# A change to a kernel

A Trainium2 kernel in Tile. Each change is traced through the code before it is run; then its result is given, and at the end why.

## The inputs

From the reference program:

~~~python
D_MODEL = 2048
BATCH = 1
SEQ = 256
DEPTH = 2
HEAD_DIM = 64
N_MIX_HEADS = D_MODEL // HEAD_DIM
A_HEADS = N_MIX_HEADS // 4
A_KV_HEADS = A_HEADS // 4
B_HEADS = N_MIX_HEADS // 4
C_HEADS = N_MIX_HEADS - A_HEADS - B_HEADS
C_KV_HEADS = C_HEADS // 4
A_W = A_HEADS * HEAD_DIM
A_KV_W = A_KV_HEADS * HEAD_DIM
B_W = B_HEADS * HEAD_DIM
C_W = C_HEADS * HEAD_DIM
C_KV_W = C_KV_HEADS * HEAD_DIM
MIX_WIDTH = A_W + B_W + C_W
IN_SIZES = [A_W, A_KV_W, A_KV_W, B_W, B_W, B_W, C_W, C_KV_W, C_KV_W]
IN_WIDTH = sum(IN_SIZES)
IN_SPLITS = [int(v) for v in np.cumsum(IN_SIZES)[:-1]]
WINDOW = 128
A_BLOCK = 128
T5_BUCKETS = 32
T5_MAX_DIST = 128
GRID_W = 64
NA_ROWS_MAX = 8
NA_COLS = 16
NA_QCOLS = 16
C_BLOCK = 128
ROPE_THETA = 10000.0
D_FF = 4 * D_MODEL
EPS = 1e-6
MASK_VALUE = -1e30
kernel_name = "hymba_style_hybrid_encoder"
_drawn_inputs = setup_inputs
def setup_inputs(seed: int = 0) -> dict:
    key = jax.random.key(seed)
    ks = jax.random.split(key, 16)
    f32 = jnp.float32
    def nrm(k, shape, scale):
        return jax.random.normal(k, shape, f32) * scale
    return {
        "x": nrm(ks[0], (BATCH, SEQ, D_MODEL), 1.0),
        "norm_mix": 1.0 + nrm(ks[1], (DEPTH, D_MODEL), 0.02),
        "w_in": nrm(ks[2], (DEPTH, D_MODEL, IN_WIDTH), D_MODEL ** -0.5),
        "a_sink": nrm(ks[3], (DEPTH, A_HEADS), 0.5),
        "t5_table": nrm(ks[4], (T5_BUCKETS, A_HEADS), 0.5),
        "b_rpb": nrm(ks[5], (DEPTH, B_HEADS, 2 * NA_ROWS_MAX - 1, 2 * NA_COLS - 1), 0.5),
        "c_q_gain": 1.0 + nrm(ks[6], (DEPTH, HEAD_DIM), 0.02),
        "c_k_gain": 1.0 + nrm(ks[7], (DEPTH, HEAD_DIM), 0.02),
        "out_gain_a": 1.0 + nrm(ks[8], (DEPTH, A_W), 0.02),
        "out_gain_b": 1.0 + nrm(ks[9], (DEPTH, B_W), 0.02),
        "out_gain_c": 1.0 + nrm(ks[10], (DEPTH, C_W), 0.02),
        "w_o": nrm(ks[11], (DEPTH, MIX_WIDTH, D_MODEL), MIX_WIDTH ** -0.5),
        "norm_mlp": 1.0 + nrm(ks[12], (DEPTH, D_MODEL), 0.02),
        "w_up": nrm(ks[13], (DEPTH, D_MODEL, D_FF), D_MODEL ** -0.5),
        "w_down": nrm(ks[14], (DEPTH, D_FF, D_MODEL), D_FF ** -0.5),
        "norm_final": 1.0 + nrm(ks[15], (D_MODEL,), 0.02),
    }
def setup_inputs(seed=0):
    import zlib
    import numpy as np
    out = dict(_drawn_inputs(seed))
    spreads = {}
    factors = {'a_sink': 8.0,
     'c_q_gain': 5.568,
     'c_k_gain': 5.201,
     'out_gain_a': 6.288,
     'out_gain_b': 6.2,
     'out_gain_c': 4.218,
     'norm_mlp': 3.061,
     'norm_final': 2.754}
    for name, (base, spread) in spreads.items():
        noise = np.random.default_rng([zlib.crc32(name.encode()), seed]).standard_normal(out[name].shape)
        drawn = base * np.exp(spread * noise) if base else spread * noise
        out[name] = __import__('jax').numpy.asarray(drawn.astype(out[name].dtype))
    for name, factor in factors.items():
        out[name] = (out[name] * factor).astype(out[name].dtype)
    return out
~~~

## The kernel

This version passes the check below. Parts that the changes do not touch are left out, as marked.

~~~python
from collections import deque
from contextlib import ExitStack, nullcontext
import numpy as np
import concourse.bass as bass
import concourse.tile as tile
from concourse import mybir
from concourse._compat import with_exitstack
from concourse.masks import make_identity
F32 = mybir.dt.float32
F32R = mybir.dt.float32r
AF = mybir.ActivationFunctionType
ALU = mybir.AluOpType
AX = mybir.AxisListType
P = 128
D = 2048
L = 2
NT = 2
# ... lines 18 to 20 left out
NKB = D // P
IN_CHUNKS = ("qa", "kva", "kvc", "qc0", "qc1", "vb", "b0", "b1")
OUT_ORDER = "ACB"
GROUP_BLOCKS = {"A": (0, 1), "B": (2, 3), "C": (4, 5, 6, 7)}
def f(ap):
    return ap.bitcast(F32)
@with_exitstack
# ... lines 28 to 36 stand in the diff
    sp = ctx.enter_context(tc.tile_pool(name="sp", bufs=1))
    pp = ctx.enter_context(tc.tile_pool(name="pp", bufs=1, space=bass.MemoryType.PSUM))
    drp = ctx.enter_context(tc.tile_pool(name="drp", bufs=1, space=bass.MemoryType.DRAM))
    uid = [0]
    def nm(s):
        uid[0] += 1
        return f"{s}_{uid[0]}"
    def big(dt, *shape):
# ... lines 45 to 50 stand in the diff
        return pp.tile([P, 512], F32, tag="bank", bufs=6, name=nm("mm"))
    def tr_bank():
        return pp.tile([P, 512], F32, tag="bank", bufs=6, name=nm("tr"))
    def score_banks():
        return pp.tile([P, 4, 256], F32, tag="S", bufs=1, name=nm("S"))
    ident = cp.tile([P, P], F32, name="ident")
    make_identity(nc, ident)
    gn = cp.tile([P, L, 3, NKB], F32, name="gn")
    x = cp.tile([P, NT, D], F32, name="x")
    cs = cp.tile([P, 320], F32, name="cs")
    cos_t = cs[:, 0:128].rearrange("p (t d) -> p t d", t=NT)
# ... lines 62 to 69 stand in the diff
    nc.vector.memset(zero1, 0.0)
    negsink = cp.tile([P, L, 8], F32, name="negsink")
    avec = drp.tile([8, 512], F32, name="avec")
    ctab, stab = {}, {}
    def load_x(c0, c1):
        nc.sync.dma_start(x[:, :, c0:c1], x_in[:, c0:c1].rearrange("(t p) d -> p t d", p=P))
    def setup_loads():
        nc.sync.dma_start(cs, cst)
        nc.sync.dma_start(rp, rowp.rearrange("p (l k) -> p l k", l=L))
    def setup_tables():
        nc.vector.tensor_scalar(negsink, rp[:, :, 0:8], -1.0, None, op0=ALU.mult)
        for l in range(L):
            nc.vector.tensor_scalar(rp[:, l, 8:72], rp[:, l, 8:72], 0.125, None, op0=ALU.mult)
            for which, off in (("q", 8), ("k", 72)):
                g = rp[:, l:l + 1, off:off + 64]
                c = cp.tile([P, NT, 64], F32, name=f"ctab_{which}{l}")
                s = cp.tile([P, NT, 64], F32, name=f"stab_{which}{l}")
                nc.vector.tensor_mul(c, cos_t, g.to_broadcast([P, NT, 64]))
                for a in range(4):
                    b = a ^ 1
                    nc.vector.tensor_mul(s[:, :, 16 * a:16 * a + 16], sin_t[:, :, 16 * a:16 * a + 16],
                                         g[:, :, 16 * b:16 * b + 16].to_broadcast([P, NT, 16]))
                ctab[which, l], stab[which, l] = c, s
    def setup_avec():
        t5x = cp.tile([33, 8], F32, name="t5x")
        nc.vector.memset(t5x[32:33, :], NEG)
        nc.sync.dma_start(t5x[0:32, :], t5)
        oh = dp.tile([33, 512], F32, tag="mid", bufs=6, name="oh")
        nc.sync.dma_start(oh, onehot)
        avs = dp.tile([8, 512], F32, tag="mid", bufs=6, name="avs")
        def mm():
            avp = tr_bank()
            nc.tensor.matmul(avp[0:8, :], t5x, oh, start=True, stop=True)
            nc.vector.tensor_copy(avs, avp[0:8, :])
            nc.sync.dma_start(avec, avs)
        add(mm, cost=0.9, delay=15.0)
    bgq = []
    flags = set()
# ... lines 108 to 119 left out
    def add(fn, cost, after=(), delay=0, front=False):
        p = Piece()
        p.fn, p.cost, p.after, p.delay, p.at, p.done = fn, cost, after, delay, cur[0], None
        bgq.insert(0 if front else len(bgq), p)
        return p
# ... lines 125 to 141 left out
    def need(flag):
        while flag not in flags:
            emit(bgq[0])
    def halves(rows):
        return rows.rearrange("p k (s c) -> p s k c", s=2)
    def hprep(key, gcol, j, hT, ss, done, fin_rs, queue=True):
# ... lines 148 to 153 left out
        def half(h):
            ps = tr_bank()
# ... lines 156 to 160 left out
            rows = big(F32R, 2, 512)
# ... lines 162 to 165 left out
            src = [ps[:, kk * 256:(kk + 1) * 256] for kk in range(2)]
# ... lines 167 to 182 left out
        add(p1, 0.45, after=(a,), delay=(0,))
    def mean_eps(ss, n_in, scale):
        tot = small(2)
        nc.vector.tensor_reduce(tot, ss.rearrange("p (t j) -> p t j", t=2), axis=AX.X, op=ALU.add)
        ms = small(2)
        nc.vector.tensor_scalar(ms, tot, scale, EPS, op0=ALU.mult, op1=ALU.add)
        return ms
    def rsqrt(ms, n):
        r = small(n)
        nc.gpsimd.tensor_tensor(r, ms, mhalf[:, 0:n], op=ALU.pow)
        return r
    def q_transposes(src, pr0, qT):
        ps = tr_bank()
# ... lines 196 to 200 left out
        for par in range(2):
            lo, hi = 64 * par, 64 * par + 64
            nc.scalar.copy(qT[0:64, par::2, :], psr[lo:hi, :, :])
        for par in range(2):
            lo, hi = 64 * par, 64 * par + 64
            nc.vector.tensor_sub(qT[64:128, par::2, :], psr[lo:hi, :, :], f(qT[0:64, par::2, :]))
    def k_transposes(src, pr0, npr, kh, kl):
        ps = tr_bank()
# ... lines 209 to 215 left out
        for rows, z, par in parts:
            nc.scalar.copy(kh[rows, par::2, :], z)
        for rows, z, par in parts:
            nc.vector.tensor_sub(kl[rows, par::2, :], z, f(kh[rows, par::2, :]))
    def v_split(ps, parts, t, r):
        src = [ps[:, c0:c0 + nh * 64].rearrange("p (h d) -> p h d", h=nh) for c0, nh, _ in parts]
        for s, (_, _, V) in zip(src, parts):
            nc.scalar.activation(V[:, t, :, 0, :], s, AF.Copy, scale=r)
        for s, (_, _, V) in zip(src, parts):
            nc.vector.scalar_tensor_tensor(V[:, t, :, 1, :], s, r, f(V[:, t, :, 0, :]),
                                           op0=ALU.mult, op1=ALU.subtract)
    def rope(raw, H, which, l, outs):
# ... lines 228 to 230 left out
        nc.scalar.activation(sq, flat, AF.Square, bias=zero1[:, 0:1])
# ... lines 232 to 240 left out
        t2 = big(F32, NT, H, 64)
        ct, st = ctab[which, l], stab[which, l]
        for t in range(NT):
            cb = ct[:, t:t + 1, :].to_broadcast([P, H, 64])
            nc.gpsimd.tensor_mul(t1[:, t, :, :], raw[:, t, :, :], cb)
            for a in range(4):
                b = a ^ 1
                sb = st[:, t:t + 1, 16 * a:16 * a + 16].to_broadcast([P, H, 16])
# ... lines 249 to 260 left out
        after = list(preps) + last_s[-1:]
# ... lines 262 to 265 left out
    def unit_scores(u):
        S = score_banks()
        for s in range(4):
            qh, kh, qb = u.slot(s)
# ... lines 270 to 277 left out
        if u.kind == "C":
            nc.vector.tensor_reduce(negm, S, axis=AX.X, op=ALU.max, negate=True)
            nc.vector.tensor_mul(negm, negm, u.rq)
            src = [S[:, s, :] for s in range(4)]
        else:
# ... lines 283 to 291 left out
            src = [p[:, s, :] for s in range(4)]
# ... lines 293 to 305 left out
    def unit_transp(u):
        u.ph = big(F32R, 2, 512)
        u.pl = big(F32R, 2, 512)
        for kb in range(2):
            ps = tr_bank()
# ... lines 311 to 315 left out
    def unit_pv(u):
        ps = tr_bank()
# ... lines 318 to 326 left out
        else:
            n = 0
            for kb in range(2):
                for pt in (u.ph, u.pl):
                    nc.tensor.matmul(ps, u.V[:, kb, u.kv, :, :], pt[:, kb, :], start=n == 0, stop=n == 3)
                    n += 1
        ot = dp.tile([64, 512], F32, tag="mid", bufs=6, name=nm("ot"))
        nc.scalar.copy(ot, ps[64:128, :])
        raw = u.raw()
        for par in range(2):
            rows = slice(64 * par, 64 * par + 64)
            if u.kind == "B":
                nc.vector.tensor_add(raw[rows, u.blk, :], ps[0:64, par * 256:(par + 1) * 256],
                                     ot[:, par * 256:(par + 1) * 256])
            else:
                pv = ps.rearrange("p (h c) -> p h c", h=4)
                ov = ot.rearrange("p (h c) -> p h c", h=4)
                nc.vector.tensor_add(raw[rows, :, u.qb * P:(u.qb + 1) * P], pv[0:64, par::2, :], ov[:, par::2, :])
        if u.last:
            add(lambda: u.finish(raw), 0.0, delay=2.6, front=True)
    def mix_prep(l, grp, blk, raw, mixT, sqacc, done):
        m = big(F32R, 2, 2, 256)
        mixT[blk] = m
        for kk in range(2):
            g = gn[:, l, 1, 2 * blk + kk:2 * blk + kk + 1]
            nc.scalar.activation(m[:, 0, kk, :], raw[:, kk, :], AF.Copy, scale=g)
            nc.vector.scalar_tensor_tensor(m[:, 1, kk, :], raw[:, kk, :], g, f(m[:, 0, kk, :]),
                                           op0=ALU.mult, op1=ALU.subtract)
        sq = mid(F32, 2, 256)
        nc.gpsimd.tensor_mul(sq, raw, raw)
        first = blk == GROUP_BLOCKS[grp][0]
        if first:
            acc = sp.tile([P, 256], F32, tag="sqacc", bufs=3, name=nm("sqacc"))
            sqacc[grp] = acc
            nc.gpsimd.tensor_add(acc, sq[:, 0, :], sq[:, 1, :])
        else:
            acc = sqacc[grp]
            for kk in range(2):
                nc.gpsimd.tensor_add(acc, acc, sq[:, kk, :])
        if blk == GROUP_BLOCKS[grp][-1]:
            add(lambda: mix_rs(l, grp, acc, done), 0.45, delay=D_SQ)
            flags.add(("mix", l, grp))
# ... lines 369 to 375 stand in the diff
        done["r" + grp] = rsqrt(ms, 2)
# ... lines 377 to 384 stand in the diff
            a = h_tile[i][:, int(part == "lh"), kk, t * P:(t + 1) * P]
            return nc.tensor.matmul(banks[t][:, 0:n], a, (wl if part == "hl" else wh)[:, i, :],
                                    start=first and i == 0 and part == "hh",
                                    stop=last and i == len(sub) - 1 and part == stop).ins
        if hook[0]:
# ... lines 390 to 401 left out
                    one(t, i, part)
    state = {}
    def layer_steps(l):
        st = {"hT": [None] * 8, "ss": small(8), "mixT": [None] * 8, "sqacc": {}, "rg": {}, "V": {}, "q": {}, "k": {}}
        state[l] = st
# ... lines 407 to 414 stand in the diff
            if name in ("b0", "b1"):
                qs = big(F32, NT, 512)
                for t in range(NT):
                    nc.scalar.activation(qs[:, t, :], banks[t], AF.Copy, scale=r[:, t:t + 1])
                qT, kh, kl = big(F32R, 4, 256), big(F32R, 4, 256), big(F32R, 4, 256)
                pq = add(lambda: q_transposes(qs, 0, qT), 0.45, delay=D_QK)
                i = int(name[1])
                pk = add(lambda: k_transposes(qs, 2, 2, kh, kl), 0.45, after=(pq,), delay=(2.6,))
                for u in range(2):
                    queue_unit(b_unit(l, st, 4 * i + 2 * u, qT, kh, kl), pq, pk)
            elif name == "vb":
                V = [big(F32R, NT, 4, 2, 64) for _ in range(2)]
                st["V"]["B"] = V
                for t in range(NT):
                    v_split(banks[t], [(0, 4, V[0]), (256, 4, V[1])], t, r[:, t:t + 1])
            elif name == "kvc":
                raw = mid(F32, NT, 4, 64)
                V = big(F32R, NT, 4, 2, 64)
                st["V"]["C"] = V
                for t in range(NT):
                    nc.scalar.activation(raw[:, t].rearrange("p h d -> p (h d)"), banks[t][:, 0:256], AF.Copy,
                                         scale=r[:, t:t + 1])
                    v_split(banks[t], [(256, 4, V)], t, r[:, t:t + 1])
                ks = mid(F32, NT, 256)
                def outs(t, a, b):
                    nc.gpsimd.tensor_add(ks[:, t, :].rearrange("p (h d) -> p h d", h=4), a, b)
                rope(raw, 4, "k", l, outs)
                kh, kl = big(F32R, 4, 256), big(F32R, 4, 256)
                st["k"]["C"] = (kh, kl)
                st["kC"] = add(lambda: k_transposes(ks, 0, 2, kh, kl), 0.45, delay=D_RK)
            elif name in ("qc0", "qc1"):
                raw = big(F32, NT, 8, 64)
                for t in range(NT):
                    nc.scalar.activation(raw[:, t].rearrange("p h d -> p (h d)"), banks[t], AF.Copy,
                                         scale=r[:, t:t + 1])
                qs = big(F32, NT, 512)
                def outs(t, a, b):
                    nc.gpsimd.tensor_add(qs[:, t, :].rearrange("p (h d) -> p h d", h=8), a, b)
                rq = rope(raw, 8, "q", l, outs)
# ... lines 454 to 471 left out
            else:
# ... lines 473 to 479 left out
                for g in range(2):
                    bias = bias_a(g)
# ... lines 482 to 484 left out
        for name in IN_CHUNKS:
# ... lines 486 to 489 left out
            box = {}
            for k in range(nst):
                src = w_in[l, ti]
                ti += 1
                def pre(k=k, nk=nk):
                    need((("mix", l), (k * nk + nk - 1) // 2))
                def mm(wh, wl, k=k, nk=nk, nst=nst, n=n, box=box, name=name):
                    if k == 0:
                        box["b"] = [mm_bank(), mm_bank()]
                    hts = [halves(st["hT"][(k * nk + i) // 2]) for i in range(nk)]
                    mode_b(box["b"], hts, wh, wl, [(k * nk + i) % 2 for i in range(nk)], k == 0, k == nst - 1, n)
                    if k == nst - 1:
                        proj_evac(name, box["b"])
                steps.append(Step(src, nk, n, pre, mm))
        st["hT2"], st["ss2"] = [None] * 8, small(8)
        i = 0
        for grp in OUT_ORDER:
            blks = GROUP_BLOCKS[grp]
            for j in range(4):
                box = {}
                for bi, blk in enumerate(blks):
                    src = w_o[l, i]
                    i += 1
                    def pre(grp=grp):
                        need(("mix", l, grp))
                    def mm(wh, wl, grp=grp, j=j, bi=bi, blk=blk, nb=len(blks), box=box):
                        if bi == 0:
                            box["b"] = [mm_bank(), mm_bank()]
                        mode_b(box["b"], [st["mixT"][blk]] * 2, wh, wl, [0, 1], bi == 0, bi == nb - 1)
                        if bi == nb - 1:
                            need(("mixr", l, grp))
                            r = st["rg"]["r" + grp]
                            for t in range(NT):
                                xs = x[:, t, j * 512:(j + 1) * 512]
                                nc.vector.scalar_tensor_tensor(xs, box["b"][t], r[:, t:t + 1], xs,
                                                               op0=ALU.mult, op1=ALU.add)
# ... lines 526 to 571 stand in the diff
                        if k == 0:
                            box["b"] = [mm_bank(), mm_bank()]
                            box["w"] = []
                        final = l == L - 1 and g == 7 and j == 3
                        hts = [uT[4 * g + k]] * 2
                        mode_b(box["b"], hts, wh, wl, [0, 1], k == 0, k == 3, blocks=(0,) if final else (0, 1))
                        box["w"].append((hts, wh, wl))
                        if k < 3:
# ... lines 580 to 587 stand in the diff
                            tail = [mm_bank(), mm_bank()]
                            for c in range(2):
                                cols = slice(c * 256, c * 256 + 256)
                                for i, (hts, vh, vl) in enumerate(box["w"]):
# ... lines 592 to 599 stand in the diff
                        evac(0)
# ... lines 601 to 612 stand in the diff
            hprep(l + 1, 0, j, st["hT"], st["ss"], ("mix", l + 1), st["rs_mix"])
        else:
            final_chunk(j)
    fin = {}
    def final_chunk(j):
        if not fin:
            fin["ss"] = small(9)
            fin["g"] = [big(F32, 1024) for _ in range(2)]
            for h in range(2):
                nc.sync.dma_start(fin["g"][h], gfin[:, h * 1024:(h + 1) * 1024])
        for t in range(NT):
            square(j, t)
            xs = x[:, t, j * 512:(j + 1) * 512]
            nc.gpsimd.tensor_mul(xs, xs, fin["g"][j // 2][:, (j % 2) * 512:(j % 2) * 512 + 512])
    def square(j, t):
        square_cols(t, j * 512, 512, fin["ss"][:, t * 4 + j:t * 4 + j + 1])
    def square_cols(t, c, n, acc):
        junk = mid(F32, 512)
        nc.scalar.activation(junk[:, 0:n], x[:, t, c:c + n], AF.Square, bias=zero1[:, 0:1], accum_out=acc)
    def final_block(t):
        if t == 0:
            square(3, t)
        tot = small(1)
        nc.vector.tensor_reduce(tot, fin["ss"][:, 4 * t:4 * t + 4 + t], axis=AX.X, op=ALU.add)
        ms = small(1)
        nc.vector.tensor_scalar(ms, tot, 1.0 / D, EPS, op0=ALU.mult, op1=ALU.add)
        r = rsqrt(ms, 1)
        o = out[t * P:(t + 1) * P, :]
        nc.scalar.activation(x[:, t, 1024:1536], x[:, t, 1024:1536], AF.Copy, scale=r)
        xs = x[:, t, 1536:2048]
        nc.vector.scalar_tensor_tensor(xs, xs, r, fin["g"][1][:, 512:1024], op0=ALU.mult, op1=ALU.mult)
        nc.scalar.dma_start(o[:, 1024:2048], x[:, t, 1024:2048])
# ... lines 645 to 661 stand in the diff
            if key not in st:
                st[key] = mid(F32, 2, 256)
            return st[key]
        u.raw = raw
        blk = kv + GROUP_BLOCKS[kind][0]
        u.finish = lambda r: mix_prep(l, kind, blk, r, st["mixT"], st["sqacc"], st["rg"])
        return u
    def b_unit(l, st, h0, qT, kh, kl):
        u = Unit()
        u.kind, u.l, u.qT, u.kh, u.kl = "B", l, qT, kh, kl
        hq = h0 % 4
# ... lines 673 to 686 stand in the diff
        blk = h0 // 4
        key = ("raw", "B", blk)
        u.blk = (h0 // 2) % 2
        u.last = u.blk == 1
        def raw():
            if key not in st:
                st[key] = mid(F32, 2, 256)
            return st[key]
        u.raw = raw
        u.V = st["V"]["B"][h0 // 4]
        u.finish = lambda r: mix_prep(l, "B", blk + GROUP_BLOCKS["B"][0], r, st["mixT"], st["sqacc"], st["rg"])
        return u
# ... lines 699 to 723 stand in the diff
    for _ in range(N_WARM):
        nc.tensor.matmul(wb, warm[:, 0:P], warm, start=True, stop=True)
    load_x(0, 256)
    nc.scalar.dma_start(gn, gains.rearrange("p (l k b) -> p l k b", l=L, k=3))
# ... lines 728 to 736 stand in the diff
        for _ in range(N_WARM - 2):
            last_pe[0] = nc.tensor.matmul(wb, warm[:, 0:P], warm, start=True, stop=True).ins
    with tc.issue_after(last_act[0]):
        split(0)
    ns = 1
    for i, s in enumerate(steps):
        while nl < min(len(steps), i + LOOK_LOAD):
            load(nl)
            nl += 1
        if s.pre:
            s.pre()
        if i < 8:
            def between(i=i):
                todo = [lambda: split(i + 1)] + [lambda: prep[(i + 1) // 2][0]((i + 1) % 2)] * (i < 7)
# ... lines 751 to 753 left out
                for j, t in ([((i - 1) // 2, (i - 1) % 2)] if i else []) + ([(3, 1)] if i == 7 else []):
                    with pinned():
                        prep[j][1](t)
                    last_act[0] = last_sq[0]
            hook[0] = between
            ns = i + 2
# ... lines 760 to 767 stand in the diff
        if i == 8:
            with tc.issue_after(last_lo[0]):
                setup_tables()
        tick()
def _bucket_onehot():
    rel = 255 - np.arange(512)
    n = np.abs(rel)
    nf = np.maximum(n, 1).astype(np.float32)
    large = 8 + (np.log(nf / np.float32(8)) / np.float32(np.log(16.0)) * np.float32(8) + np.float32(1e-5)).astype(np.int32)
    large = np.minimum(large, 15)
    b = np.where(rel > 0, 16, 0) + np.where(n < 8, n, large)
    b = np.where(n <= 128, b, 32)
    return (np.arange(33)[:, None] == b[None, :]).astype(np.float32)
def _consts():
    c = np.zeros((P, 320), np.float32)
    tok = np.arange(256)
    freqs = np.float32(10000.0) ** (-np.arange(0, 32, 2, dtype=np.float32) / np.float32(32))
    for t in range(NT):
        tk = tok[t * P:(t + 1) * P]
        for ax, pos in ((0, tk // 64), (1, tk % 64)):
            ang = pos.astype(np.float32)[:, None] * freqs[None, :]
            co, si = np.cos(ang.astype(np.float64)), np.sin(ang.astype(np.float64))
# ... lines 790 to 794 left out
    col = np.arange(P) % 64
    start = np.clip(col - 8, 0, 48)[:, None]
    key = 63 - np.arange(64)[None, :]
    c[:, 256:320] = np.where((key >= start) & (key < start + 16), 0.0, NEG)
    return c
def _in_columns():
    r = np.arange
    qa, ka, va, qb, kb, vb, qc, kc, vc = 0, 512, 640, 768, 1280, 1792, 2304, 3328, 3584
    cols = {
        "vb": r(vb, vb + 512),
        "b0": np.concatenate([r(qb, qb + 256), r(kb, kb + 256)]),
        "b1": np.concatenate([r(qb + 256, qb + 512), r(kb + 256, kb + 512)]),
        "kvc": r(kc, vc + 256),
        "qc0": r(qc, qc + 512),
        "qc1": r(qc + 512, qc + 1024),
        "qa": r(qa, qa + 512),
        "kva": r(ka, va + 128),
    }
    return [cols[n] for n in IN_CHUNKS]
# ... lines 814 to 819 stand in the diff
    o = {}
    o["x"] = a["x"].reshape(256, D)
    o["w_in"] = np.stack([np.concatenate([_pack(a["w_in"][l][:, c], 2 if len(c) == 512 else 4) for c in cols])
                          for l in range(L)])
    rows = {"A": 0, "B": 512, "C": 1024}
    width = {"A": 512, "B": 512, "C": 1024}
# ... lines 826 to 836 stand in the diff
    rowp = np.concatenate([a["a_sink"], a["c_q_gain"], a["c_k_gain"]], axis=1)
    o["rowp"] = np.broadcast_to(rowp.reshape(1, L * 136), (P, L * 136))
    o["t5"] = a["t5_table"]
    fl = a["b_rpb"][:, :, ::-1, ::-1]
    o["rpb"] = np.pad(fl, ((0, 0), (0, 0), (0, 0), (48, 48))).reshape(L * 8, 15 * 127)
    o["gfin"] = np.broadcast_to(a["norm_final"].reshape(1, D), (P, D))
    o["cst"] = _consts()
    o["onehot"] = _bucket_onehot()
    return {k: np.ascontiguousarray(v) for k, v in o.items()}
_ORDER = ["x", "w_in", "w_o", "w_up", "w_down", "gains", "rowp", "t5", "rpb", "gfin", "cst", "onehot"]
_OUTS = [((256, D), "float32")]
def _build(nc, packed):
    from concourse import mybir as _mybir
    args, arrays = [], {}
    for name in _ORDER:
        a = packed[name]
        arrays[f"in_{name}_dram"] = a
        args.append(nc.dram_tensor(f"in_{name}_dram", a.shape, _mybir.dt.from_np(a.dtype), kind="ExternalInput").ap())
    for i, (shape, dtype) in enumerate(_OUTS):
        dt = _mybir.dt.from_np(np.dtype(dtype))
        args.append(nc.dram_tensor(f"out_{i}_dram", shape, dt, kind="ExternalOutput").ap())
# ... lines 858 to 860 left out
def kernel(**inputs):
# ... lines 862 to 866 left out
    return r.results[0]["out_0_dram"].reshape(1, 256, D)
~~~

## The check

Each version is built for the chip and then run in the instruction-level simulator with its race detector on. The run must end, and the outputs must be finite and agree with the reference within bounds. A version can fail by a data race, a semaphore race, a deadlock, NaN or inf, wrong values, a read of memory that it has not written, or a refusal by the build. The simulator fills memory that was never written with NaN and refuses most reads of bytes that still belong to an earlier tile. Tile gives a tile its slot at its first write; tiles of one tag take their slots in the order in which the code first writes them, while other ready work may be reordered; a deadlock over slots is found when the kernel is built.

## Change 1, to the kernel above

~~~diff
--- before.py
+++ after.py
@@ -28,9 +28,9 @@
 def tile_trunk(ctx: ExitStack, tc: tile.TileContext, x_in, w_in, w_o, w_up, w_down,
                gains, rowp, t5, rpb, gfin, cst, onehot, out):
     nc = tc.nc
-    LOOK_LOAD, LOOK_SPLIT, BUDGET = 7, 2, 2.2
+    LOOK_LOAD, LOOK_SPLIT, LOOK_PREP, BUDGET = 7, 2, 5, 2.2
     N_WARM = 6
-    D_X, D_S, D_SS, D_T, D_PV, D_QK, D_RQ, D_RK, D_SQ = 6.0, 6.0, 7.0, 18.0, 6.0, 6.0, 24.0, 16.0, 6.0
+    D_X, D_S, D_SS, D_T, D_PV, D_QK, D_RQ, D_RK, D_SQ, D_R = 6.0, 6.0, 7.0, 18.0, 6.0, 6.0, 24.0, 16.0, 6.0, 4.0
     cp = ctx.enter_context(tc.tile_pool(name="cp", bufs=1))
     wp = ctx.enter_context(tc.tile_pool(name="wp", bufs=1))
     dp = ctx.enter_context(tc.tile_pool(name="dp", bufs=1))
@@ -45,6 +45,10 @@
         return dp.tile([P, *shape], dt, tag="big", bufs=24, name=nm("big"))
     def mid(dt, *shape):
         return dp.tile([P, *shape], dt, tag="mid", bufs=6, name=nm("mid"))
+    def side(*shape):
+        return sp.tile([P, 1024], F32, tag="side", bufs=4, name=nm("side"))
+    def spare(dt):
+        return wp.tile([P, 2, 512], dt, tag="spare", bufs=2, name=nm("spare"))
     def small(n):
         return sp.tile([P, n], F32, tag="small", bufs=24, name=nm("sm"))
     def mm_bank():
@@ -62,8 +66,9 @@
     sin_t = cs[:, 128:256].rearrange("p (t d) -> p t d", t=NT)
     mask_b = cs[:, 256:320]
     rp = cp.tile([P, L, 136], F32, name="rp")
-    ones = cp.tile([P, 64], F32, name="ones")
-    nc.vector.memset(ones, 1.0)
+    full = cp.tile([P, P], F32, name="full")
+    nc.vector.memset(full, 1.0)
+    rrow = cp.tile([P, 256], F32, name="rrow")
     mhalf = cp.tile([P, 16], F32, name="mhalf")
     nc.vector.memset(mhalf, -0.5)
     zero1 = cp.tile([P, 1], F32, name="zero1")
@@ -369,7 +374,7 @@
     def mix_rs(l, grp, acc, done):
         ps = tr_bank()
         for t in range(NT):
-            nc.tensor.matmul(ps[:, t * 64:(t + 1) * 64], acc[:, t * P:(t + 1) * P], ones, start=True, stop=True)
+            nc.tensor.matmul(ps[:, t * 64:(t + 1) * 64], acc[:, t * P:(t + 1) * P], full[:, 0:64], start=True, stop=True)
         ms = small(2)
         nc.vector.tensor_scalar(ms, ps[:, 0:128].rearrange("p (t c) -> p t c", t=2)[:, :, 0],
                                 1.0 / (256 * len(GROUP_BLOCKS[grp])), EPS, op0=ALU.mult, op1=ALU.add)
@@ -377,8 +382,9 @@
         flags.add(("mixr", l, grp))
     steps = []
     class Step:
-        def __init__(self, src, kk, n, pre, mm):
-            self.src, self.kk, self.n, self.pre, self.mm = src, kk, n, pre, mm
+        def __init__(self, src, kk, n, pre, mm, fourth=True, loads=None, prep=None, raw=None, post=None):
+            self.src, self.kk, self.n, self.pre, self.mm, self.fourth = src, kk, n, pre, mm, fourth
+            self.loads, self.prep, self.raw, self.post = loads or [], prep, raw, post
     def mode_b(banks, h_tile, wh, wl, sub, first, last, n=512, blocks=(0, 1)):
         def one(t, i, part):
             kk = sub[i]
@@ -407,8 +413,17 @@
         def rs_mix():
             st["r"] = rsqrt(mean_eps(st["ss"], 4, 1.0 / D), 2)
         def mlp_rs():
-            st["r2"] = small(2)
-            nc.vector.reciprocal(st["r2"], mean_eps(st["ss2"], 4, 1.0 / D))
+            r = rsqrt(mean_eps(st["ss2"], 4, 1.0 / D), 2)
+            def rows():
+                dg = mid(F32, 2, P)
+                for t in range(NT):
+                    nc.vector.tensor_scalar(dg[:, t, :], ident, r[:, t:t + 1], None, op0=ALU.mult)
+                ps = tr_bank()
+                for t in range(NT):
+                    nc.tensor.matmul(ps[:, t * P:(t + 1) * P], full, dg[:, t, :], start=True, stop=True)
+                nc.vector.tensor_copy(rrow, ps[:, 0:256])
+                flags.add(("rrow", l))
+            add(rows, 0.45, delay=D_R, front=True)
         st["rs_mix"] = rs_mix
         def proj_evac(name, banks):
             r = st["r"]
@@ -526,46 +541,66 @@
                             if grp == OUT_ORDER[-1]:
                                 hprep(l, 2, j, st["hT2"], st["ss2"], ("mlp", l), mlp_rs)
                     steps.append(Step(src, 2, 512, pre, mm))
-        uT = {}
+        uT, sT = {}, {}
         def up_steps(g):
-            for c in range(2):
-                fc = 2 * g + c
+            out_ = []
+            for q in range(4 * g, 4 * g + 4):
                 box = {}
-                for k in range(8):
-                    def pre(k=k):
-                        need((("mlp", l), k))
-                    def mm(wh, wl, k=k, c=c, fc=fc, box=box):
-                        if k == 0:
-                            box["b"] = [mm_bank() for _ in range(2 if c else 4)]
-                            if c:
-                                sb = score_banks().rearrange("p (b i) n -> p b (i n)", i=2)
-                                box["b"] += [sb[:, 0], sb[:, 1]]
-                        ht = st["hT2"][k]
-                        for kk in range(2):
-                            for fs in range(4):
-                                nc.tensor.matmul(box["b"][fs], wh[:, kk, fs * P:(fs + 1) * P], ht[:, kk, :],
-                                                 start=k == 0 and kk == 0, stop=False, skip_group_check=True)
-                        for kk in range(2):
-                            for fs in range(4):
-                                nc.tensor.matmul(box["b"][fs][:, 0:256], wl[:, kk, fs * P:(fs + 1) * P],
-                                                 ht[:, kk, 0:256],
-                                                 start=False, stop=k == 7 and kk == 1, skip_group_check=True)
-                        if k == 7:
-                            for b in range(2):
-                                a = mid(F32, 512)
-                                for i in range(2):
-                                    o, ai = box["b"][2 * b + i], a[:, i * 256:(i + 1) * 256]
-                                    nc.scalar.copy(ai, o[:, 256:512])
-                                    nc.vector.tensor_add(ai, ai, o[:, 0:256])
-                                nc.vector.scalar_tensor_tensor(a, a, 0.0, a, op0=ALU.max, op1=ALU.mult)
-                                u = big(F32R, 2, 2, 256)
-                                uf = u.rearrange("p s k c -> p s (k c)")
-                                nc.scalar.copy(uf[:, 0, :], a)
-                                nc.vector.tensor_sub(uf[:, 1, :], a, f(uf[:, 0, :]))
-                                uT[2 * fc + b] = u
-                    steps.append(Step(w_up[l, fc * 8 + k], 2, 512, pre, mm))
-        def down_steps(g):
-            for j in range(4):
+                def evac(q=q, box=box):
+                    need(("rrow", l))
+                    a = mid(F32, 2, 256)
+                    for i in range(2):
+                        nc.scalar.copy(a[:, i, :], box["b"][i][:, 256:512])
+                        nc.vector.tensor_add(a[:, i, :], a[:, i, :], box["b"][i][:, 0:256])
+                    nc.vector.scalar_tensor_tensor(
+                        a, a, 0.0, rrow.rearrange("p (o c) -> p o c", o=1).to_broadcast([P, 2, 256]),
+                        op0=ALU.max, op1=ALU.mult)
+                    nc.scalar.activation(a, a, AF.Square, bias=zero1[:, 0:1])
+                    u = big(F32R, 2, 2, 256)
+                    nc.scalar.copy(u[:, 0], a)
+                    nc.vector.tensor_sub(u[:, 1], a, f(u[:, 0]))
+                    uT[q] = u
+                    if q < 28:
+                        sums_of(q, a)
+                for s in range(4):
+                    def pre(s=s):
+                        need((("mlp", l), 2 * s + 1))
+                    def mm(wh, wl, s=s, q=q, box=box, evac=evac):
+                        if s == 0:
+                            box["b"] = [mm_bank(), mm_bank()]
+                        for kk in range(4):
+                            ht = st["hT2"][2 * s + kk // 2][:, kk % 2, :]
+                            for fs in range(2):
+                                nc.tensor.matmul(box["b"][fs], wh[:, kk, fs * P:(fs + 1) * P], ht,
+                                                 start=s == 0 and kk == 0, stop=False, skip_group_check=True)
+                        for kk in range(4):
+                            ht = st["hT2"][2 * s + kk // 2][:, kk % 2, :]
+                            for fs in range(2):
+                                nc.tensor.matmul(box["b"][fs][:, 0:256], wl[:, kk, fs * P:(fs + 1) * P], ht[:, 0:256],
+                                                 start=False, stop=s == 3 and kk == 3, skip_group_check=True)
+                        if s == 3 and q > 0:
+                            evac()
+                    out_.append(Step(w_up[l, q * 4 + s], 4, 256, pre, mm, fourth=g == 0,
+                                     post=evac if (q, s) == (1, 0) else None))
+            if g == 0:
+                out_[4].post, out_[3].post = first_evac(out_[3]), None
+            return out_
+        def first_evac(step):
+            return step.mm.__defaults__[-1]
+        def sums_of(q, a):
+            v = a.rearrange("p k (t c) -> p (k t) c", t=2)
+            sm = mid(F32, 4, P)
+            a11, a21, a12 = v[:, 0, :], v[:, 1, :], v[:, 2, :]
+            nc.vector.tensor_sub(sm[:, 0:2, :], v[:, 0:4:3, :], v[:, 1:2, :].to_broadcast([P, 2, P]))
+            nc.vector.scalar_tensor_tensor(sm[:, 2, :], sm[:, 1, :], -1.0, a11, op0=ALU.mult, op1=ALU.subtract)
+            nc.vector.scalar_tensor_tensor(sm[:, 3, :], sm[:, 2, :], -1.0, a12, op0=ALU.mult, op1=ALU.subtract)
+            t = big(F32R, 2, 4, P)
+            nc.scalar.copy(t[:, 0], sm)
+            nc.vector.tensor_sub(t[:, 1], sm, f(t[:, 0]))
+            sT[q] = t
+        def down_steps(g, js):
+            out_ = []
+            for j in js:
                 box = {}
                 for k in range(4):
                     def mm(wh, wl, j=j, k=k, box=box):
@@ -580,8 +615,7 @@
                             return
                         def evac(t):
                             xs = x[:, t, j * 512:(j + 1) * 512]
-                            nc.vector.scalar_tensor_tensor(xs, box["b"][t], st["r2"][:, t:t + 1], xs,
-                                                           op0=ALU.mult, op1=ALU.add)
+                            nc.vector.tensor_add(xs, xs, box["b"][t])
                         if final:
                             evac(0)
                             final_block(0)
@@ -592,8 +626,7 @@
                                     mode_b([None, tail[c]], hts, vh[:, :, cols], vl[:, :, cols], [0, 1],
                                            i == 0, i == 3, n=256, blocks=(1,))
                                 xs = x[:, 1, 1536 + c * 256:1792 + c * 256]
-                                nc.vector.scalar_tensor_tensor(xs, tail[c][:, 0:256], st["r2"][:, 1:2], xs,
-                                                               op0=ALU.mult, op1=ALU.add)
+                                nc.vector.tensor_add(xs, xs, tail[c][:, 0:256])
                                 square_cols(1, 1536 + c * 256, 256, fin["ss"][:, 7 + c:8 + c])
                             final_block(1)
                             return
@@ -601,12 +634,84 @@
                         evac(1)
                         if g == 7:
                             layer_end(l, j)
-                    steps.append(Step(w_down[l, (g * 4 + j) * 4 + k], 2, 512, None, mm))
-        up_steps(0)
-        for g in range(8):
-            if g < 7:
-                up_steps(g + 1)
-            down_steps(g)
+                    out_.append(Step(w_down[l, (g * 4 + j) * 4 + k], 2, 512, None, mm, fourth=g == 7))
+            return out_
+        def strassen_steps(g):
+            raw, t2, box = {}, {}, {}
+            def src(par, j, h):
+                return w_down[l, (g * 4 + 2 * par + j) * 4 + h] if False else w_down[l, g * 16 + (par * 2 + j) * 2 + h]
+            def left(name, q):
+                if name[0] == "A":
+                    t, kk = int(name[1]) - 1, int(name[2]) - 1
+                    return [uT[q][:, i, kk, t * P:(t + 1) * P] for i in range(2)]
+                return [sT[q][:, i, "3124".index(name[1]), :] for i in range(2)]
+            def evac(bank, t, j, sign):
+                xs = x[:, t, j * 512:(j + 1) * 512]
+                op = nc.vector.tensor_add if sign > 0 else nc.vector.tensor_sub
+                op(xs, xs, bank)
+            plan = [("P1", "A11", "a", True, (0, 0, 1)), ("P6", "S2", "a", False, (1, 0, 1)),
+                    ("P7", "S3", "d", True, (1, 1, -1)), ("P5", "S1", "a", False, (1, 1, -1)),
+                    ("P3", "S4", "a", False, (0, 1, -1)), ("P2", "A12", "b", True, (0, 0, 1)),
+                    ("P4", "A22", "d", False, (1, 0, 1))]
+            out_ = []
+            for name, lf, bk, fresh, dst in plan:
+                for h in range(2):
+                    def mm(wh, wl, name=name, lf=lf, bk=bk, fresh=fresh, dst=dst, h=h):
+                        if (name, h) == ("P1", 0):
+                            pair = score_banks().rearrange("p (b i) n -> p b (i n)", i=2)
+                            box["a"], box["d"] = pair[:, 0], pair[:, 1]
+                        if (name, h) == ("P2", 0):
+                            box["b"] = mm_bank()
+                        o = box[bk]
+                        for i in range(2):
+                            a_h, a_l = left(lf, 2 * h + i + 4 * g)
+                            nc.tensor.matmul(o, a_h, wh[:, i, :], start=fresh and h == 0 and i == 0, stop=False,
+                                             skip_group_check=True)
+                            nc.tensor.matmul(o, a_h, wl[:, i, :], start=False, stop=False, skip_group_check=True)
+                            nc.tensor.matmul(o, a_l, wh[:, i, :], start=False, stop=h == 1 and i == 1,
+                                             skip_group_check=True)
+                        if h == 1:
+                            evac(o, *dst)
+                    loads, prep, get = [], None, None
+                    if name == "P1":
+                        loads = [(("B11", h), src(0, 0, h), spare)]
+                        get = lambda h=h: raw["B11", h]
+                    elif name == "P6":
+                        loads = [(("B12", h), src(0, 1, h), None), (("B22", h), src(1, 1, h), None)]
+                        def prep(h=h):
+                            nc.vector.tensor_add(raw["B11", h], raw["B11", h], raw["B12", h])
+                            t2[h] = big(F32, 2, 512)
+                            nc.vector.tensor_add(t2[h], raw["B22", h], raw["B11", h])
+                        get = lambda h=h: t2[h]
+                    elif name == "P7":
+                        def prep(h=h):
+                            nc.vector.tensor_add(raw["B12", h], raw["B12", h], raw["B22", h])
+                        get = lambda h=h: raw["B12", h]
+                    elif name == "P5":
+                        get = lambda h=h: raw["B11", h]
+                    elif name == "P3":
+                        get = lambda h=h: raw["B22", h]
+                    elif name == "P2":
+                        loads = [(("B21", h), src(1, 0, h), None)]
+                        get = lambda h=h: raw["B21", h]
+                    else:
+                        def prep(h=h):
+                            nc.vector.tensor_add(t2[h], raw["B21", h], t2[h])
+                        get = lambda h=h: t2[h]
+                    stp = Step(None, 2, 512, None, mm, fourth=False, prep=prep, raw=get,
+                               loads=[(raw, k, v, w) for k, v, w in loads])
+                    out_.append(stp)
+            return out_
+        steps.extend(up_steps(0))
+        for g in range(7):
+            ss = down_steps(g, (2, 3)) + up_steps(g + 1)
+            hs = strassen_steps(g)
+            order = [0, 0]
+            for p_ in range(7):
+                order += [1, 0, 1] + ([0, 0] + [0] * (p_ in (1, 3, 5)) if p_ < 6 else [])
+            assert order.count(0) == len(ss) and order.count(1) == len(hs), (order.count(0), order.count(1))
+            steps.extend(hs.pop(0) if o else ss.pop(0) for o in order)
+        steps.extend(down_steps(7, range(4)))
     def layer_end(l, j):
         if l + 1 < L:
             st = state[l + 1]
@@ -645,17 +750,20 @@
         nc.vector.tensor_scalar(x[:, t, 0:1024], x[:, t, 0:1024], r, None, op0=ALU.mult)
         nc.sync.dma_start(o[:, 0:1024], x[:, t, 0:1024])
     def bias_a(kv):
-        tb = sp.tile([P, 4, 384], F32, tag="bias", bufs=2, name=nm("biasA"))
-        nc.sync.dma_start(tb, bass.AP(tensor=avec.tensor, offset=avec.offset + kv * 4 * 512,
-                                        ap=[[1, P], [512, 4], [1, 384]]))
-        return tb
+        pair = []
+        for h in range(2):
+            tb = side()[:, 0:768].rearrange("p (h k) -> p h k", h=2)
+            nc.sync.dma_start(tb, bass.AP(tensor=avec.tensor, offset=avec.offset + (kv * 4 + 2 * h) * 512,
+                                          ap=[[1, P], [512, 2], [1, 384]]))
+            pair.append(tb)
+        return pair
     def g_unit(l, st, kind, kv, qb, qT, kh, kl, V, bias=None, rq=None):
         u = Unit()
         u.rq = rq
         u.kind, u.l, u.kv, u.qb, u.qT, u.kh, u.kl, u.V = kind, l, kv, qb, qT, kh, kl, V
         u.slot = lambda s: (s, kv, qb)
         u.col = lambda s: s
-        u.bias = lambda b: bias[:, 2 * b:2 * b + 2, qb * P:qb * P + 256][:, :, ::-1]
+        u.bias = lambda b: bias[b][:, :, qb * P:qb * P + 256][:, :, ::-1]
         u.last = qb == 1
         key = ("raw", kind, kv)
         def raw():
@@ -673,14 +781,14 @@
         u.slot = lambda s: (hq + s % 2, hq + s % 2, s // 2)
         u.col = lambda s: (s % 2) * 2 + s // 2
         u.vh = [hq, hq + 1]
-        tb = sp.tile([P, 2, 6 * 127], F32, tag="bias", bufs=2, name=nm("biasB"))
-        for rr in range(2):
-            off = ((l * 8 + h0) * 15 + rr + 4) * 127
-            nc.sync.dma_start(tb[64 * rr:64 * rr + 64, :, 0:699], bass.AP(
-                tensor=rpb.tensor, offset=rpb.offset + off, ap=[[1, 64], [15 * 127, 2], [1, 699]]))
         tc_ = big(F32, 2, 6, 64)
         for h in range(2):
-            nc.gpsimd.tensor_add(tc_[:, h], tb[:, h].rearrange("p (a b) -> p a b", b=127)[:, :, 0:64],
+            tb = side()
+            for rr in range(2):
+                off = ((l * 8 + h0 + h) * 15 + rr + 4) * 127
+                nc.sync.dma_start(tb[64 * rr:64 * rr + 64, 0:699], bass.AP(
+                    tensor=rpb.tensor, offset=rpb.offset + off, ap=[[1, 64], [1, 699]]))
+            nc.gpsimd.tensor_add(tc_[:, h], tb[:, 0:762].rearrange("p (a b) -> p a b", b=127)[:, :, 0:64],
                                  mask_b.rearrange("p (o d) -> p o d", o=1).to_broadcast([P, 6, 64]))
         tf = tc_.rearrange("p h a b -> p h (a b)")
         u.bias = lambda b: tf[:, :, b * P:b * P + 256][:, :, ::-1]
@@ -699,25 +807,36 @@
     for l in range(L):
         layer_steps(l)
     raw_t, hi_t, lo_t = {}, {}, {}
+    fourth = [0]
     def load(i, halves=False):
         s = steps[i]
-        w = wp.tile([P, s.kk, s.n], F32, tag="wraw", bufs=6, name=nm("wraw"))
+        for d, key, src, make in s.loads:
+            w = spare(F32) if make else side().rearrange("p (k n) -> p k n", k=2)
+            nc.sync.dma_start(w, src.rearrange("p (k n) -> p k n", k=2))
+            d[key] = w
+        if s.src is None:
+            return
+        w = wp.tile([P, s.kk, s.n], F32, tag="wraw", bufs=5, name=nm("wraw"))
         src = s.src.rearrange("p (k n) -> p k n", k=s.kk)
         for part in ([slice(0, 1), slice(1, 2)] if halves else [slice(0, s.kk)]):
             nc.sync.dma_start(w[:, part], src[:, part])
         raw_t[i] = w
     def split(i):
         s = steps[i]
-        w = raw_t.pop(i)
-        h = wp.tile([P, s.kk, s.n], F32R, tag="whi", bufs=4, name=nm("whi"))
-        lo = wp.tile([P, s.kk, s.n], F32R, tag="wlo", bufs=4, name=nm("wlo"))
+        w = s.raw() if s.raw else raw_t.pop(i)
+        fourth[0] += s.fourth
+        if s.fourth and fourth[0] % 4 == 0:
+            h, lo = [spare(F32R).rearrange("p k n -> p (k n)").rearrange("p (k n) -> p k n", k=s.kk) for _ in range(2)]
+        else:
+            h = wp.tile([P, s.kk, s.n], F32R, tag="whi", bufs=3, name=nm("whi"))
+            lo = wp.tile([P, s.kk, s.n], F32R, tag="wlo", bufs=3, name=nm("wlo"))
         for part in ([slice(0, 1), slice(1, 2)] if i < 1 else [slice(0, s.kk)]):
             act = nc.scalar.copy(h[:, part], w[:, part]).ins
             last_lo[0] = nc.vector.tensor_sub(lo[:, part], w[:, part], f(h[:, part])).ins
         last_act[0] = act
         hi_t[i], lo_t[i] = h, lo
     st0 = state[0]
-    nl = ns = 0
+    nl = ns = npr = 0
     warm = cp.tile([P, 512], F32R, name="warm")
     nc.vector.memset(f(warm), 0.0)
     wb = mm_bank()
@@ -728,9 +847,9 @@
     load(0, halves=True)
     for i in range(1, 8):
         load_x(i * 256, (i + 1) * 256)
-        if i < 6:
+        if i < 5:
             load(i)
-    nl = 6
+    nl = 5
     prep = [hprep(0, 0, j, st0["hT"], st0["ss"], ("mix", 0), st0["rs_mix"], queue=False) for j in range(4)]
     prep[0][0](0)
     with tc.issue_after(last_pe[0]):
@@ -760,8 +879,14 @@
         while ns < min(len(steps), i + LOOK_SPLIT):
             split(ns)
             ns += 1
+        while npr < min(len(steps), i + LOOK_PREP):
+            if steps[npr].prep:
+                steps[npr].prep()
+            npr += 1
         s.mm(hi_t.pop(i), lo_t.pop(i))
         hook[0] = None
+        if s.post:
+            s.post()
         if i == 2:
             setup_loads()
             setup_avec()
@@ -814,6 +939,13 @@
 def _pack(w, nk):
     K, n = w.shape
     return w.reshape(K // (P * nk), nk, P, n).transpose(0, 2, 1, 3).reshape(K // (P * nk), P, nk * n)
+def _pack_down(w, g):
+    plain = [_pack(w[:, j * 512:(j + 1) * 512], 2) for j in range(4)]
+    if g < 7:
+        b = w.reshape(8, P, D)
+        plain[0:2] = [np.stack([b[[4 * h + par, 4 * h + par + 2], :, j * 512:(j + 1) * 512].transpose(1, 0, 2).reshape(P, 1024)
+                                for j in range(2) for h in range(2)]) for par in range(2)]
+    return np.concatenate(plain)
 def _pack_inputs(inp):
     a = {k: np.asarray(v) for k, v in inp.items()}
     cols = _in_columns()
@@ -826,11 +958,10 @@
     o["w_o"] = np.stack([np.concatenate([
         _pack(a["w_o"][l][rows[g]:rows[g] + width[g], j * 512:(j + 1) * 512], 2)
         for g in OUT_ORDER for j in range(4)]) for l in range(L)])
-    o["w_up"] = np.stack([np.concatenate([_pack(a["w_up"][l][:, j * 512:(j + 1) * 512], 2) for j in range(16)])
+    o["w_up"] = np.stack([np.concatenate([_pack(a["w_up"][l][:, q * 256:(q + 1) * 256], 4) for q in range(32)])
                           for l in range(L)])
-    o["w_down"] = np.stack([np.concatenate([
-        _pack(a["w_down"][l][g * 1024:(g + 1) * 1024, j * 512:(j + 1) * 512], 2)
-        for g in range(8) for j in range(4)]) for l in range(L)])
+    o["w_down"] = np.stack([np.concatenate([_pack_down(a["w_down"][l][g * 1024:(g + 1) * 1024], g) for g in range(8)])
+                            for l in range(L)])
     og = np.concatenate([a["out_gain_a"], a["out_gain_b"], a["out_gain_c"]], axis=1)
     gains = np.stack([a["norm_mix"], og, a["norm_mlp"]], axis=1)
     o["gains"] = gains.reshape(L, 3, NKB, P).transpose(3, 0, 1, 2).reshape(P, L * 3 * NKB)
~~~

### Trace

1. Hunks in order.
 - Constants `LOOK_PREP`, `D_R`.
 - New tags `side` (4 slots × 4096 B) and `spare` (2 × 4096 B).
 - `ones` becomes `full`; new `rrow`.
 - `mix_rs` reads `full[:, 0:64]`.
 - `Step` gains `fourth, loads, prep, raw, post`.
 - `mlp_rs` builds `rrow` through a diagonal matmul.
 - `up_steps` uses 256-column chunks with evacuation one step late for q=0, and writes `uT`, `sT`.
 - `down_steps` takes `js` and drops the `r2` scale.
 - New `strassen_steps` (tag `S`, one bank, `side`, `spare`, `big`) and an interleaving `order`.
 - `bias_a` and `b_unit` move to `side`.
 - `load`/`split` use the new tags: `wraw` 6→5, `whi`/`wlo` 4→3.
 - The main loop gains prep and post; the host packing changes.

2. Space, since the code looks full. Bytes per partition: `big` 24·4096=98304, `mid` 12288, `wraw` 20480, `whi`+`wlo` 24576, `spare` 8192, `side` 16384, `sqacc` 3072, `x` 16384. Running sum: 199680. Then gn 384, cs 1280, ident 512, rp 1088, full 512, rrow 1024, the eight rope tables 4096, warm 2048: 210624. `small` at 64 B padded ×24 is 1536, negsink 64, mhalf 64, zero1 32, t5x 32: 212352. The Trainium skill's SBUF page leaves about 208 KiB, 212992 B, usable. The printed tiles fit by a few hundred bytes; any tile in the left-out lines is not counted.

3. Row scale. The matmul of `full` with `dg` gives out[m, n] = sum over k of diag[k, n] = r[n] on every partition, so `rrow` holds r per token. `a = max(a,0)*r`, then Square gives relu²·r². The old code multiplied by 1/ms after the down projection, and r² = 1/ms. `evac` calls `need(("rrow", l))` before reading it. Values agree.

4. Does the product scheme compute A·B? `v` is indexed 2k+t: v0=A11, v1=A21, v2=A12, v3=A22. `sm` holds A11−A21, A22−A21, A21−A22−A11, A11+A22−A21−A12, matching `"3124"`.
 - Bank a: after P1 it is A11B11, added to C11. After P6 it adds (A21−A22−A11)(B11+B12+B22), going to C21. After P5 it adds (A22−A21)(B11+B12), subtracted from C22. After P3 it adds S4·B22, subtracted from C12.
 - Bank d: P7 (A11−A21)(B12+B22) is subtracted from C22; then P4 adds A22·(all four B) and goes to C21.
 - C21 collects B11: A21; B12: 0; B22: 0; B21: A22. C12 collects B12: A11 and B22: A12. C22 collects B12: A21 and B22: A22.
 The algebra holds.

5. Does a prep overwrite `B11` before P1 has split it? In `order`, P1 sits at offsets 2 and 4, P6 at 7 and 9. Step j is split at i=j−1 and prepped at i=j−4. P1's splits are at 1 and 3, P6's preps at 3 and 5, and the split loop stands above the prep loop. The T1 update comes after both readers, and P5's split (offsets 18, 20, so i=17, 19) reads it later. The counts are 24 zeros (8 down + 16 up) and 14 ones, so the assertion holds.

6. `side`: P6's loads take four slots for B12 and B22; B21's loads at i=23 and 25 follow P7's splits at 12 and 14, the last readers of B12. Slots are free by then, and B21 is released at P4's preps, i=31 and 33, before the next group's loads at 39.

7. `spare` has two slots and two users. `load` does `w = spare(F32)` for B11 of P1 (h=0 and h=1). `split` does `h, lo = [spare(F32R)... for _ in range(2)]` when `s.fourth and fourth[0] % 4 == 0`. Can both want it at once?
 - Layer 0 step count before the up steps: seven input chunks of 512 columns at 8 steps and `kva` (256 columns, nk=4) at 4 give 60; the output projection gives 8 blocks × 4 = 32. Total 92, all with `fourth=True`.
 - `up_steps(0)` has 16 steps with `fourth=g == 0`, true. Up step u has count 93+u, so u = 3, 7, 11, 15 take both spare slots (96, 100, 104, 108).

8. Place these around base, the index just after `up_steps(0)`. P1 h=0 is step base+2, h=1 is base+4. `while nl < min(len(steps), i + LOOK_LOAD)` with 7 loads step j at i=j−6: B11 h=0 at i=base−4, B11 h=1 at i=base−2. Up step u=15 is step base−1; with `LOOK_SPLIT` 2 it is split at i=base−2. In that same iteration the load loop comes first. The spare first writes therefore run: u=11's h and lo, B11 h=0, B11 h=1, then u=15's h and lo.

9. When are the B11 tiles released? Their readers are P1's split, P6's prep (`raw["B11", h]` is also rewritten in place) and P5's split, `get = lambda h=h: raw["B11", h]`, at steps base+18 and base+20. Until then both spare slots are held, so u=15's `nc.scalar.copy(h...)` has no slot.

10. Could P5's split run ahead of u=15? Its `h` is a `whi` tile, and that tag has 3 slots first written in code order. Steps base, base+1, base+2, base+3 need only uT[0], uT[1], uT[0..1], uT[2], so those could go through. Step base+4, P1 h=1, needs `left("A11", 2*1+1)` = uT[3]; base+5 is the down step k=3, again uT[3]. uT[3] comes from `evac` of q=3, called in u=15's mm at s=3. That mm needs the h and lo that have no slot. Steps base+4 to base+6 hold the three `whi` slots, so base+18's `whi` never gets one. The cycle closes: u=15's split → B11 release → P5's split → `whi` slots → P1 h=1's matmul → uT[3] → u=15's matmul. No reordering of other work breaks it, since both tags are filled in code order.

11. Remaining places. In groups 1 to 6 `up_steps(g+1)` has `fourth` false, so `spare` serves only B11: the next group's B11 loads at offsets 34 and 36 follow P5's splits. Layer 1 repeats the conflict, with counts 217+u and u=15 giving 232. `_pack_down` places blocks 4h+par and 4h+par+2 as the two i rows; `uT[2h+i]` parity par is k block 2(2h+i)+par, the same blocks. The two-dimension side DMAs stay inside 762 columns; the columns 699–761 they leave unwritten are outside the [6,64] read, whose last column is 5·127+63=698.

12. Weighing: arithmetic, bias layout and packing hold, and the printed space fits narrowly. The slot cycle on `spare` in layer 0 is independent of schedule and is met before any result exists. The forecast is that the build finds a deadlock over slots at the last up step of group 0.

Verdict before the run: it deadlocks (chance of passing: 7 in 100).

### Result

The version deadlocked.

~~~text
DeadlockException: Deadlock detected!
Tile side_835_4239 (needed by I-4240, InstDMACopy from kernel.py::815) is waiting for a slot of tag 'side' of pool 'sp' (bufs=4); all of that tag's slots are held by side_760_3831, side_761_3833, side_768_3864, side_769_3866.
Tile spare_746_3752 (needed by I-3754, InstTensorCopy from kernel.py::834) is waiting for a slot of tag 'spare' of pool 'wp' (bufs=2); all of that tag's slots are held by spare_737_3704, spare_745_3750.
Tile wraw_787_3953 (needed by I-3954, InstDMACopy from kernel.py::822) is waiting for a slot of tag 'wraw' of pool 'wp' (bufs=5); all of that tag's slots are held by wraw_724_3621, wraw_764_3851, wraw_773_3887, wraw_776_3900, wraw_780_3923.
If the tiles on a line above must be live at the same time, raise bufs= for their tag or give some of them another tag.
  line 996, in kernel: arrays = _build(nc, _pack_inputs(inputs))
  line 989, in _build: with tile.TileContext(nc) as tc:
~~~

## Trying a fix

Steps 8 and 9 hold, and the cycle of step 10 stands: `spare_746_3752` is the `h` of the last up step of group 0 in layer 0, written by the copy at line 834. Both slots are held by `spare_737_3704` and `spare_745_3750`, the two B11 loads. The `side` and `wraw` lines follow from this. The last up step must leave `spare` alone.

~~~diff
--- before.py
+++ after.py
@@ -581,5 +581,5 @@
                         if s == 3 and q > 0:
                             evac()
-                    out_.append(Step(w_up[l, q * 4 + s], 4, 256, pre, mm, fourth=g == 0,
+                    out_.append(Step(w_up[l, q * 4 + s], 4, 256, pre, mm, fourth=q < 3,
                                      post=evac if (q, s) == (1, 0) else None))
             if g == 0:
~~~

The last four up steps now split into `whi` and `wlo`, whose three slots cover a lookahead of two. The final `spare` pair before B11 belongs to u=11 and is freed by its own matmul. Four fewer counts per layer keep the multiples of four aligned, so layer 1 is cured too. `big` peaks near 22 of 24 in the groups, and no space is added. Left-out lines, the narrow SBUF total and values never yet run remain the risk. Chance of passing: 77 in 100.

The patched version passed the check.

The check passed, so no second deadlock hid behind the first. The patch cures the fault; it was not run on a chip. One step per layer, u=15, gives up its `spare` pair. The forecast's "The last four up steps now split into `whi` and `wlo`" changes only u=15; u=12 to 14 did so before. The layer 1 repeat was not tested alone.

## Why change 1 failed

The rule comes from the check's stated slot order: the slots of one tag go out in the order of the first writes in the code. Tiles that stay live must therefore not hold all of a tag's slots ahead of one whose result their own releases need. Before the change every split used `whi` and `wlo` alone, in step order, and almost all of those pairs were released by the matmuls of their own steps, none of which waited on a later split. The exception is the last down chunk of layer 1, whose last step reads all four pairs in `box["w"]`; with `bufs=4` these fit together.

On a chip. The build stops while the instructions are being ordered, so no program exists and nothing reaches a chip.

The trace in hindsight. Steps 7 to 10 decided it: counts 96, 100, 104, 108, B11 loads at i=base−4 and base−2, then the split at i=base−2. All recount correctly.

Step 10 overstates one link: "Steps base+4 to base+6 hold the three `whi` slots". Base+6 is j=3, k=0 and needs only uT[0], so nothing printed forces it to keep its slot. Base+4 and base+5 wait on uT[3], and base+7 (P6) cannot be split before it: its `t2` is a `big` tile whose first write follows that of uT[3] in the code. Later `whi` tiles queue behind base+7, so the cycle stands although the tag need not be full. The message has no line for `whi`, which fits this.

Step 2's 212352 B rests on an assumed padding and skips left-out lines. The patched version adds no tile and was built, which supports the fit but not the exact total. Step 11's layer 1 repeat was not run by itself: the patch takes u=15 off `spare` in both layers at once.

To carry over. When a second kind of tile borrows a small tag, list the tag's first writes in code order across the lookahead loops, and check that the long-lived tiles ahead of a short one do not hold all of the tag's slots while they need that short one's result before they are released.
